# Expert loop, TensorE queue: one shared unit body with short branches for the tail work, in place of one full copy per tail count

A Trainium2 kernel in raw Bass, reviewed for correctness before it was run.

## The reference

~~~python
import math
import jax, jax.numpy as jnp
from jax import lax
import numpy as np
D_MODEL = 1024
BATCH = 1
SEQ = 1024
DEPTH = 1
N_MEM = 256
D_MIX = D_MODEL
D_RNN = D_MIX // 2
RNN_HEADS = 8
RNN_HEAD_DIM = D_RNN // RNN_HEADS
CONV_WIDTH = 4
LRU_C = 8.0
D_POOL = D_MIX // 4
POOL_WINDOWS = (2, 4, 8, 16)
POOL_GROUPS = len(POOL_WINDOWS)
POOL_GROUP_DIM = D_POOL // POOL_GROUPS
MAX_WINDOW = max(POOL_WINDOWS)
D_XATTN = D_MIX // 4
XATTN_HEADS = 4
XATTN_HEAD_DIM = D_XATTN // XATTN_HEADS
D_IN = 2 * D_RNN + D_POOL + D_XATTN
N_EXPERTS = 32
TOP_K = 4
D_FF = D_MODEL
SWIGLU_ALPHA = 1.702
SWIGLU_LIMIT = 7.0
MOE_BLOCK = 128
RMS_EPS = 1e-6
kernel_name = "hymba_rglru_pool_memxattn_moe"
def rmsnorm(x, g):
    xf = x.astype(jnp.float32)
    y = xf * lax.rsqrt(jnp.mean(xf * xf, axis=-1, keepdims=True) + RMS_EPS)
    return (y * g.astype(jnp.float32)).astype(x.dtype)
def causal_depthwise_conv(u, w, b):
    y = lax.conv_general_dilated(
        u, w[:, None, :].astype(u.dtype), window_strides=(1,),
        padding=[(CONV_WIDTH - 1, 0)],
        dimension_numbers=("NWC", "WIO", "NWC"),
        feature_group_count=u.shape[-1])
    return y + b.astype(u.dtype)
def rg_lru(u, w_a, b_a, w_i, b_i, lam):
    B, S, C = u.shape
    uh = u.reshape(B, S, RNN_HEADS, RNN_HEAD_DIM)
    r = jax.nn.sigmoid(jnp.einsum("bshi,hij->bshj", uh, w_a).reshape(B, S, C) + b_a)
    i = jax.nn.sigmoid(jnp.einsum("bshi,hij->bshj", uh, w_i).reshape(B, S, C) + b_i)
    log_a = -LRU_C * r.astype(jnp.float32) * jax.nn.softplus(-lam.astype(jnp.float32))
    a = jnp.exp(log_a)
    mult = jnp.sqrt(jnp.maximum(-jnp.expm1(2.0 * log_a), 0.0))
    is_start = (jnp.arange(S) == 0)[None, :, None]
    mult = jnp.where(is_start, 1.0, mult)
    bx = mult * (i * u).astype(jnp.float32)
    def combine(left, right):
        a1, b1 = left
        a2, b2 = right
        return a1 * a2, a2 * b1 + b2
    _, h = lax.associative_scan(combine, (a, bx), axis=1)
    return h.astype(u.dtype)
def multiscale_pool(u, w_pool, scale):
    B, S, _ = u.shape
    uf = u.astype(jnp.float32).reshape(B, S, POOL_GROUPS, POOL_GROUP_DIM)
    csum = jnp.cumsum(uf, axis=1)
    cpad = jnp.pad(csum, ((0, 0), (MAX_WINDOW, 0), (0, 0), (0, 0)))
    pos = jnp.arange(1, S + 1, dtype=jnp.float32)[None, :, None]
    outs = []
    for g, w in enumerate(POOL_WINDOWS):
        prev = cpad[:, MAX_WINDOW - w: MAX_WINDOW - w + S, g]
        mean = (csum[:, :, g] - prev) / jnp.minimum(pos, float(w))
        outs.append(mean - uf[:, :, g])
    d = jnp.stack(outs, axis=2).astype(u.dtype)
    y = jnp.einsum("bsgi,gij->bsgj", d, w_pool).reshape(B, S, D_POOL)
    return y * scale
def memory_cross_attention(q, mem_n, w_mem_kv):
    B, S, _ = q.shape
    kv = mem_n @ w_mem_kv
    k, v = jnp.split(kv, 2, axis=-1)
    qh = q.reshape(B, S, XATTN_HEADS, XATTN_HEAD_DIM)
    kh = k.reshape(B, -1, XATTN_HEADS, XATTN_HEAD_DIM)
    vh = v.reshape(B, -1, XATTN_HEADS, XATTN_HEAD_DIM)
    s = jnp.einsum("bshd,bmhd->bhsm", qh, kh).astype(jnp.float32) * (XATTN_HEAD_DIM ** -0.5)
    p = jax.nn.softmax(s, axis=-1).astype(vh.dtype)
    o = jnp.einsum("bhsm,bmhd->bshd", p, vh)
    return o.reshape(B, S, D_XATTN)
def moe_ffn(x, w_router, b_router, w_gu, b_gu, w_down, b_down):
    B, S, D = x.shape
    T = B * S
    TK = T * TOP_K
    xt = x.reshape(T, D)
    logits = (xt @ w_router + b_router).astype(jnp.float32)
    top_vals, top_idx = lax.top_k(logits, TOP_K)
    gates = jax.nn.softmax(top_vals, axis=-1)
    flat_e = top_idx.reshape(-1).astype(jnp.int32)
    flat_tok = jnp.arange(TK, dtype=jnp.int32) // TOP_K
    order = jnp.argsort(flat_e, stable=True)
    sorted_e = flat_e[order]
    sorted_tok = flat_tok[order]
    sorted_gate = gates.reshape(-1)[order]
    counts = jnp.bincount(flat_e, length=N_EXPERTS)
    padded = ((counts + MOE_BLOCK - 1) // MOE_BLOCK) * MOE_BLOCK
    pad_end = jnp.cumsum(padded)
    pad_start = pad_end - padded
    start = jnp.cumsum(counts) - counts
    dest = pad_start[sorted_e] + (jnp.arange(TK, dtype=jnp.int32) - start[sorted_e])
    n_blocks = (TK + N_EXPERTS * (MOE_BLOCK - 1) + MOE_BLOCK - 1) // MOE_BLOCK
    n_pad = n_blocks * MOE_BLOCK
    buf_tok = jnp.full((n_pad,), T, jnp.int32).at[dest].set(sorted_tok)
    buf_gate = jnp.zeros((n_pad,), jnp.float32).at[dest].set(sorted_gate)
    block_start = jnp.arange(n_blocks, dtype=jnp.int32) * MOE_BLOCK
    block_e = jnp.minimum(jnp.searchsorted(pad_end, block_start, side="right"), N_EXPERTS - 1)
    xpad = jnp.concatenate([xt, jnp.zeros((1, D), xt.dtype)], axis=0)
    def expert_block(args):
        e, tok = args
        xb = xpad[tok]
        gu = xb @ w_gu[e] + b_gu[e]
        g, up = jnp.split(gu, 2, axis=-1)
        g = jnp.minimum(g, SWIGLU_LIMIT)
        up = jnp.clip(up, -SWIGLU_LIMIT, SWIGLU_LIMIT)
        glu = g * jax.nn.sigmoid(g * SWIGLU_ALPHA)
        return ((up + 1.0) * glu) @ w_down[e] + b_down[e]
    yb = lax.map(expert_block, (block_e, buf_tok.reshape(n_blocks, MOE_BLOCK)))
    y = yb.reshape(n_pad, D) * buf_gate[:, None].astype(yb.dtype)
    out = jnp.zeros((T + 1, D), yb.dtype).at[buf_tok].add(y)[:T]
    return out.reshape(B, S, D)
def setup_inputs(seed: int = 0) -> dict:
    key = jax.random.key(seed)
    ks = jax.random.split(key, 24)
    f32 = jnp.float32
    L = DEPTH
    def nrm(k, shape, scale):
        return jax.random.normal(k, shape, f32) * scale
    a_c = jax.random.uniform(ks[9], (L, D_RNN), f32, 0.9, 0.999)
    a0 = a_c ** (1.0 / LRU_C)
    lru_lambda = jnp.log(a0) - jnp.log1p(-a0)
    return {
        "x": nrm(ks[0], (BATCH, SEQ, D_MODEL), 1.0),
        "mem": nrm(ks[1], (BATCH, N_MEM, D_MODEL), 1.0),
        "norm_mix_g": 1.0 + nrm(ks[2], (L, D_MODEL), 0.02),
        "w_in": nrm(ks[3], (L, D_MODEL, D_IN), D_MODEL ** -0.5),
        "conv_w": nrm(ks[4], (L, CONV_WIDTH, D_RNN), CONV_WIDTH ** -0.5),
        "conv_b": nrm(ks[5], (L, D_RNN), 0.01),
        "w_rg_a": nrm(ks[6], (L, RNN_HEADS, RNN_HEAD_DIM, RNN_HEAD_DIM), RNN_HEAD_DIM ** -0.5),
        "b_rg_a": nrm(ks[7], (L, D_RNN), 0.01),
        "w_rg_i": nrm(ks[8], (L, RNN_HEADS, RNN_HEAD_DIM, RNN_HEAD_DIM), RNN_HEAD_DIM ** -0.5),
        "b_rg_i": nrm(ks[10], (L, D_RNN), 0.01),
        "lru_lambda": lru_lambda,
        "w_pool": nrm(ks[11], (L, POOL_GROUPS, POOL_GROUP_DIM, POOL_GROUP_DIM), POOL_GROUP_DIM ** -0.5),
        "pool_scale": 1.0 + nrm(ks[12], (L, D_POOL), 0.1),
        "mem_norm_g": 1.0 + nrm(ks[13], (L, D_MODEL), 0.02),
        "w_mem_kv": nrm(ks[14], (L, D_MODEL, 2 * D_XATTN), D_MODEL ** -0.5),
        "w_out": nrm(ks[15], (L, D_MIX, D_MODEL), D_MIX ** -0.5),
        "norm_ffn_g": 1.0 + nrm(ks[16], (L, D_MODEL), 0.02),
        "w_router": nrm(ks[17], (L, D_MODEL, N_EXPERTS), D_MODEL ** -0.5),
        "b_router": nrm(ks[18], (L, N_EXPERTS), 0.01),
        "w_gu": nrm(ks[19], (L, N_EXPERTS, D_MODEL, 2 * D_FF), D_MODEL ** -0.5),
        "b_gu": nrm(ks[20], (L, N_EXPERTS, 2 * D_FF), 0.01),
        "w_down": nrm(ks[21], (L, N_EXPERTS, D_FF, D_MODEL), D_FF ** -0.5),
        "b_down": nrm(ks[22], (L, N_EXPERTS, D_MODEL), 0.01),
        "final_norm_g": 1.0 + nrm(ks[23], (D_MODEL,), 0.02),
    }
def reference(x, mem, norm_mix_g, w_in, conv_w, conv_b, w_rg_a, b_rg_a, w_rg_i, b_rg_i,
              lru_lambda, w_pool, pool_scale, mem_norm_g, w_mem_kv, w_out, norm_ffn_g,
              w_router, b_router, w_gu, b_gu, w_down, b_down, final_norm_g):
    for l in range(DEPTH):
        h = rmsnorm(x, norm_mix_g[l])
        proj = h @ w_in[l]
        u_rnn = proj[..., :D_RNN]
        g_rnn = proj[..., D_RNN:2 * D_RNN]
        u_pool = proj[..., 2 * D_RNN:2 * D_RNN + D_POOL]
        q_mem = proj[..., 2 * D_RNN + D_POOL:]
        y_rnn = rg_lru(causal_depthwise_conv(u_rnn, conv_w[l], conv_b[l]),
                       w_rg_a[l], b_rg_a[l], w_rg_i[l], b_rg_i[l], lru_lambda[l])
        y_rnn = y_rnn * jax.nn.gelu(g_rnn)
        y_pool = multiscale_pool(u_pool, w_pool[l], pool_scale[l])
        y_mem = memory_cross_attention(q_mem, rmsnorm(mem, mem_norm_g[l]), w_mem_kv[l])
        mixed = jnp.concatenate([y_rnn, y_pool, y_mem], axis=-1)
        x = x + mixed @ w_out[l]
        x = x + moe_ffn(rmsnorm(x, norm_ffn_g[l]), w_router[l], b_router[l],
                        w_gu[l], b_gu[l], w_down[l], b_down[l])
    return rmsnorm(x, final_norm_g)
_drawn_inputs = setup_inputs
def setup_inputs(seed=0):
    import zlib
    import numpy as np
    out = dict(_drawn_inputs(seed))
    spreads = {}
    factors = {'b_rg_a': 52.001,
     'b_rg_i': 31.595,
     'mem_norm_g': 4.605,
     'b_gu': 8.0,
     'b_down': 8.0,
     'final_norm_g': 8.448,
     'b_router': 2.97}
    for name, (base, spread) in spreads.items():
        noise = np.random.default_rng([zlib.crc32(name.encode()), seed]).standard_normal(out[name].shape)
        drawn = base * np.exp(spread * noise) if base else spread * noise
        out[name] = __import__('jax').numpy.asarray(drawn.astype(out[name].dtype))
    for name, factor in factors.items():
        out[name] = (out[name] * factor).astype(out[name].dtype)
    return out
~~~

## The kernel before

This version passed the check below.

Parts that the change does not touch are left out, as marked.

~~~python
import math
import concourse.bass as bass
import numpy as np
from concourse import mybir
from contextlib import ExitStack
F32 = mybir.dt.float32
F32R = mybir.dt.float32r
I32 = mybir.dt.int32
U32 = mybir.dt.uint32
ALU = mybir.AluOpType
ACT = mybir.ActivationFunctionType
AX = mybir.AxisListType
P = 128
SEQ, D = 1024, 1024
TT, KT = SEQ // P, D // P
HALF = 512
N_MEM = 256
MT = N_MEM // P
D_RNN, D_POOL, D_XATTN = 512, 256, 256
D_IN = 2 * D_RNN + D_POOL + D_XATTN
RT, PT_ = D_RNN // P, D_POOL // P
CONV = 4
POOL_WINDOWS = (2, 4, 8, 16)
PAD = max(POOL_WINDOWS)
HEADS, HD = 4, 64
E, TOPK = 32, 4
FF = D
EPS = 1e-6
LRU_C = 8.0
SWIGLU_ALPHA, SWIGLU_LIMIT = 1.702, 7.0
GLU_TOP = SWIGLU_LIMIT / (1.0 + math.exp(-SWIGLU_ALPHA * SWIGLU_LIMIT))
TAIL, TAILS = 32, 2
UNIT = P + TAIL * TAILS
UNITS_PER_E = -(-SEQ // UNIT)
CAP = UNITS_PER_E * UNIT
ROWS_ALL = E * CAP
LISTS = ROWS_ALL // P // 3
DUMP = P
ROWS = SEQ + DUMP
NP = KT + KT // 2
PIECE = 2 * FF
QUARTER = FF // 4
RAW = 4
RING = 6
LAST = 3
BIAS_ROWS = 4
V_CONVW, V_CONVB, V_BA, V_BI, V_LAM, V_PS, V_GMIX, V_GMEM, V_N = 0, 16, 20, 24, 28, 32, 34, 42, 50
# ... lines 48 to 52 left out
def mixer_phase(nc, dram, scratch, shared):
    ctx = ExitStack()
    with ctx:
        start = {"raw": shared["raw_start"]}
        def sb(name, shape, dt=F32):
            tensor = ctx.enter_context(nc.sbuf_tensor(name, shape, dt))
# ... lines 59 to 62 left out
        def sem(name):
            return ctx.enter_context(nc.semaphore(name))
# ... lines 65 to 173 left out
        NORMED = TT + MT
# ... lines 175 to 182 left out
        NPROJ = D_IN // P
        PROJ = [c for r in range(RT) for c in (r, RT + r)] + [2 * RT, 2 * RT + 1, 2 * RT + 2, 2 * RT + 3]
        N_POOL, N_Q = 2 * RT, 2 * RT + 2
# ... lines 186 to 191 left out
        AHEAD = 1
        SHARED = TT - AHEAD
        K_PARTS = [slice(0, RT), slice(RT, RT + PT_), slice(RT + PT_, KT)]
# ... lines 195 to 277 left out
        def _(pool):
# ... lines 279 to 298 left out
            pool.iota(iota_e[:, :], [[1, E]], base=0, channel_multiplier=0,
                      allow_small_or_imprecise_dtypes=True).then_inc(consts, 1)
            pool.iota(iota_p[:, :], [[0, 1]], base=0, channel_multiplier=1,
                      allow_small_or_imprecise_dtypes=True).then_inc(consts, 1)
            pool.iota(tokid[:, :], [[P, TT]], base=0, channel_multiplier=1).then_inc(consts, 1)
            for j in range(PT_):
                pool.iota(inv_w[:, j, :], [[1, PAD]], base=1, channel_multiplier=0,
                          allow_small_or_imprecise_dtypes=True).then_inc(consts, 1)
            pool.iota(run[:, :], [[CAP, E]], base=0, channel_multiplier=0,
                      allow_small_or_imprecise_dtypes=True).then_inc(consts, 1)
            pool.memset(blockdiag[:, :, :], 0.0).then_inc(pool_step, 1)
            pool.wait_ge(pool_step, 4)
# ... lines 311 to 334 left out
            pool.memset(pick_in[:, :, :], 1.0).then_inc(const_set, 1)
            pool.memset(bias[:, 0:QUARTER], 0.0).then_inc(const_set, 1)
            pool.memset(bias[:, QUARTER:], 1.0).then_inc(const_set, 1)
            pool.wait_ge(const_set, 6)
            for q in range(4):
                pool.memset(bias[32 * q:32 * q + 1, :], float(q % 2)).then_inc(const_set, 1)
            pool.wait_ge(const_set, 10)
            mine = pick_in[:, 1, :].rearrange("p (q s) -> p q s", q=4)
# ... lines 343 to 357 left out
        def _(act):
# ... lines 359 to 422 left out
            def gate_values(c):
# ... lines 424 to 426 left out
                nc.scalar.activation(r_f, bank(4, 2).rearrange("p b n -> p (b n)"), ACT.Sigmoid,
                                     bias=vec[:, V_BA + c:V_BA + c + 1]).then_inc(sig_done, 1)
                nc.scalar.activation(i_f, bank(6, 2).rearrange("p b n -> p (b n)"), ACT.Sigmoid,
                                     bias=vec[:, V_BI + c:V_BI + c + 1]).then_inc(sig_done, 1)
                act.wait_ge(sig_done, 2 * c + 1)
                nc.scalar.activation(m_t, r_f, ACT.Tanh, scale=lam[:, 7, c:c + 1]).then_inc(tanh_done, 1)
# ... lines 433 to 505 left out
            act.wait_ge(const_set, 12)
            nc.scalar.activation(shared["pick"][:, :, :], pick_in[:, :, :], ACT.Copy).then_inc(pick_done, 1)
            g_evac(0)
            w_in_hi(3)
# ... lines 510 to 592 left out
        def _(dve):
# ... lines 594 to 598 left out
            V = nc.vector
# ... lines 600 to 727 left out
            W = PAD + SEQ
# ... lines 729 to 779 left out
            def norm(t):
# ... lines 781 to 787 left out
                V.scalar_tensor_tensor(h2[i], x2[i], rs2[:, i:i + 1], g2_row, ALU.mult, ALU.mult).then_inc(h2_done, 1)
            def pick(t):
                dve.wait_ge(logits_ready, t + 1)
                link(V.tensor_tensor(logits[:, :], bank(6)[:, 0, P:P + E], b_r_row[:, :], ALU.add))
# ... lines 792 to 888 left out
        def _(pe):
            T = nc.tensor
# ... lines 891 to 960 left out
            def pool_map(j):
# ... lines 962 to 966 left out
                for h in range(2):
                    T.matmul(bank(6 + h)[:, 0, :], blockdiag[:, 2 * RT + j, :], pool_d[:, h * HALF:(h + 1) * HALF],
                             start=True, stop=True).then_inc(pool_ready, 1)
            def scores(t):
                if t == 0:
# ... lines 972 to 1084 left out
            def fold_parts(t):
# ... lines 1086 to 1088 left out
                else:
                    pe.wait_ge(consts, 9)
                T.matmul(bank(6)[:, 0, P:P + E], part, fold[:, :], start=True, stop=True).then_inc(logits_ready, 1)
            def rank(t):
                pe.wait_ge(mask_done, t + 1)
# ... lines 1094 to 1096 left out
                T.matmul(bank(7)[:, 0, 0:E], lower[:, :], mask[:, :], start=True, stop=True)
                T.matmul(bank(7)[:, 0, E:2 * E], ones[:, :], mask[:, :], start=True, stop=True).then_inc(rank_ready, 1)
            first_out_project()
            for t in range(1, TT):
# ... lines 1101 to 1130 left out
def expert_phase(nc, dram, scratch, shared, out):
    ctx = ExitStack()
    with ctx:
        def sb(name, shape, dt=F32):
            return ctx.enter_context(nc.sbuf_tensor(name, shape, dt))
        def sem(name):
            return ctx.enter_context(nc.semaphore(name))
# ... lines 1138 to 1194 left out
        GATE_UP = (0, 2 * HALF, HALF, 3 * HALF)
        BANK_TAIL, BANK_DOWN = 4, 6
# ... lines 1197 to 1202 left out
        def n_units(eng):
            return eng.value_load(utab[0:1, 3 * P:3 * P + 1], min_val=1, max_val=E + TOPK * SEQ // UNIT)
        def per_tails(eng, tails, emit):
            with eng.If(tails < 1):
                emit(0)
# ... lines 1208 to 1213 left out
        def _(sp):
            n = n_units(sp)
            def load_bias(expert):
                for q in range(4):
                    sp.dma_start(bias_rows[32 * q + 1:32 * q + 1 + BIAS_ROWS, :],
                                 scratch["bias"][bass.ds(expert, 1), q].rearrange("a r n -> (a r) n")).then_inc(bias_in, 16)
            first = unit_value(sp, 0, 0, E - 1)
            load_bias(first)
            for p in range(RAW, RING):
                load_piece(sp, dram, shared, first, p)
            with sp.Fori(0, n) as u:
                expert = unit_value(sp, 0, u, E - 1)
                after = unit_value(sp, 0, u + 1, E - 1)
                for j in range(RING, RING + NP):
                    if j == RING + 2:
                        hold(sp, bias_done, u + 1, held["sp"])
                        load_bias(after)
                    hold(sp, raw_used[j // RING - 1], RING * u + j % RING + 1, held["sp"])
                    hold(sp, lo_done, NP * u + j - RING + 1, held["sp"])
                    if j < NP:
                        load_piece(sp, dram, shared, expert, j)
                    else:
                        with sp.If(u + 1 < n):
                            load_piece(sp, dram, shared, after, j - NP)
                        with sp.Else():
                            i = j - NP
                            if i == 0:
# ... lines 1241 to 1255 left out
        def _(pool):
            n = n_units(pool)
            def load_lists(main, tail, row0, signal):
                pool.dma_start(main[:, :], scratch["table"][bass.ds(row0, P), :]).then_inc(signal, 16)
                pool.dma_start(tail[:, :], scratch["table"][bass.ds(row0 + P, TAILS * TAIL), :]).then_inc(signal, 16)
            def gather(tails):
                pool.indirect_dma_start(
                    out=x_rows[:, :], out_offset=None, in_=scratch["h2"],
                    in_offset=bass.IndirectOffsetOnAxis(ap=next_list[:, 0:1], axis=0)).then_inc(x_in, 16)
                def rest(rows):
                    if rows:
                        pool.indirect_dma_start(
                            out=x_tail[0:rows, :], out_offset=None, in_=scratch["h2"],
                            in_offset=bass.IndirectOffsetOnAxis(ap=next_tail[0:rows, 0:1], axis=0)).then_inc(x_in, 16)
                    else:
                        pool.dma_start(stand_in[:, 0, :], scratch["table"][0:1, :]).then_inc(x_in, 16)
                per_tails(pool, tails, lambda t: rest(t * TAIL))
            def lists_next(u):
                load_lists(next_list, next_tail, unit_value(pool, 1, u, ROWS_ALL - UNIT), next_in)
# ... lines 1275 to 1282 left out
            for i in range(2):
                pool.dma_start(stand_in[:, 1, :], scratch["table"][0:1, :]).then_inc(added, 16)
                pool.wait_ge(added, 16 * (i + 1))
            pool.wait_ge(x_in, 32)
            lists_next(1)
            pool.wait_ge(next_in, 64)
            pool.wait_ge(xT_ready, 2)
            pool.wait_ge(xT_tail_ready, 1)
            gather(unit_value(pool, 2, 1, TAILS))
            pool.wait_ge(x_in, 64)
            lists_next(2)
            with pool.Fori(0, n) as u:
                tails = unit_value(pool, 2, u, TAILS)
                hold(pool, xT_ready, 2 * u + 4, held["pool"])
                hold(pool, xT_tail_ready, u + 2, held["pool"])
                with pool.If(u + 1 < n):
                    hold(pool, next_in, 32 * u + 96, held["pool"])
                    gather(unit_value(pool, 2, u + 2, TAILS))
                    hold(pool, y_gated, u + 2, held["pool"])
                    pool.indirect_dma_start(
                        out=scratch["acc"], out_offset=bass.IndirectOffsetOnAxis(ap=this_list[:, 0:1], axis=0),
                        in_=y[:, :], in_offset=None, compute_op=ALU.add).then_inc(added, 16)
                    hold(pool, y_tail_gated, u + 1, held["pool"])
                    def add_rest(rows):
                        if rows:
                            pool.indirect_dma_start(
                                out=scratch["acc"], out_offset=bass.IndirectOffsetOnAxis(ap=this_tail[0:rows, 0:1], axis=0),
                                in_=y_tail[0:rows, :], in_offset=None, compute_op=ALU.add).then_inc(added, 16)
                        else:
                            pool.dma_start(stand_in[:, 1, :], scratch["table"][0:1, :]).then_inc(added, 16)
                    per_tails(pool, tails, lambda t: add_rest(t * TAIL))
                    hold(pool, x_in, 32 * u + 96, held["pool"])
                    lists_next(u + 3)
                    hold(pool, added, 32 * u + 64, held["pool"])
                    lists_this(u + 1)
            hold(pool, next_in, 32 * n + 64, held["pool"])
            pool.iota(x_rows[:, :], [[1, SEQ]], base=0, channel_multiplier=0,
                      allow_small_or_imprecise_dtypes=True).then_inc(token_no_set, 1)
        @block.scalar
        def _(act):
            n = n_units(act)
            S = nc.scalar
            def split_hi(j):
                S.activation(w_hi[:, j % RING, :], raw(j % RING), ACT.Copy).then_inc(hi_done, 1)
            def x_hi(item, half):
                act.wait_ge(xT_ready, item + 1)
                S.activation(xT[:, 4 * half:4 * half + 4, 0, :], rows_transposed(1 + 2 * half), ACT.Copy).then_inc(xT_hi_done, 1)
            def x_tail_copy(turn, tails):
                def emit(t):
                    if t:
                        act.wait_ge(xT_tail_ready, turn)
                        S.activation(xT_tail[:, :, 0:t * TAIL],
                                     ps[:, 0, :].rearrange("p (k s) -> p k s", k=KT)[:, :, 0:t * TAIL], ACT.Copy)\
                            .then_inc(xT_tail_done, 1)
                    else:
                        act.sem_inc(xT_tail_done, 1)
                per_tails(act, tails, emit)
            def round_bias(turn):
                act.wait_ge(bias_in, 64 * turn)
                S.activation(bias[:, :], bias_rows[:, :], ACT.Copy).then_inc(bias_done, 1)
            act.sem_inc(y_gated, 1)
            S.activation(gatesT[:, :], ps[0:3 * E, 2, 0:3 * P], ACT.Copy)
            act.preload_act_table(ACT.Gelu_apprx_sigmoid)
# ... lines 1346 to 1352 left out
            for j in range(RAW, RING):
                act.wait_ge(raw_in[j], 16)
                split_hi(j)
            with act.Fori(0, n) as u:
                tails = unit_value(act, 2, u, TAILS)
                tails_next = unit_value(act, 2, u + 1, TAILS)
                def refill(j):
                    def emit():
                        act.wait_ge(mm_done, NP * u + j - RING + 1)
                        act.wait_ge(raw_in[j % RING], 16 * NP // RING * u + 16 * (j // RING + 1))
                        split_hi(j)
                    if j < NP:
                        emit()
                    else:
                        with act.If(u + 1 < n):
                            emit()
                def gated(half):
                    act.wait_ge(gu_ready, 3 * u + 1 + 2 * half)
                    if half:
                        act.wait_ge(h_done, 2 * u + 1)
# ... lines 1373 to 1376 left out
                def gate_y():
                    act.wait_ge(mm_done, NP * (u + 1))
                    act.wait_ge(this_in, 32 * (u + 1))
                    act.wait_ge(added, 32 * u + 32)
                    S.activation(y[:, :], ps[:, BANK_DOWN:BANK_DOWN + 2, :].rearrange("p b n -> p (b n)"), ACT.Copy,
                                 scale=this_list[:, 1:2].bitcast(F32)).then_inc(y_gated, 1)
                def unit(t):
                    for j in range(RING, RING + 3):
                        refill(j)
                    if t:
                        act.wait_ge(raw_used[1], RING * u + KT - RING)
                        S.activation(glu_tail[:, 0:t, :], ps[:, BANK_TAIL:BANK_TAIL + t, 0:QUARTER],
                                     ACT.Gelu_apprx_sigmoid).then_inc(glu_tail_done, 1)
                    else:
                        act.sem_inc(glu_tail_done, 1)
                    refill(RING + 3)
                    if t:
                        act.wait_ge(hT_tail_ready, u + 1)
                        for g in range(t):
                            last = S.activation(hT_tail[:, :, g, :].rearrange("p (q j) s -> p j q s", q=4),
                                                ps[:, BANK_TAIL + g, 0:2 * P].rearrange("p (j q s) -> p j q s", j=2, q=4),
                                                ACT.Copy)
                        last.then_inc(hT_tail_done, 1)
                    else:
                        act.sem_inc(hT_tail_done, 1)
                    round_bias(u + 2)
                    gated(0)
# ... lines 1404 to 1413 left out
                    if t:
                        act.wait_ge(raw_used[1], RING * (u + 1))
                        act.wait_ge(added, 32 * u + 32)
                        for g in range(t):
                            for h in range(2):
                                last = S.activation(y_tail[g * TAIL:(g + 1) * TAIL, h * HALF:(h + 1) * HALF],
                                                    ps[2 * h * TAIL:(2 * h + 1) * TAIL, BANK_TAIL + g, :], ACT.Copy)
                        last.then_inc(y_tail_even, 1)
                    else:
                        act.sem_inc(y_tail_even, 1)
                    refill(NP + 3)
                    x_tail_copy(u + 2, tails_next)
                    refill(NP + 4)
                    gate_y()
                    refill(NP + 5)
                    if t:
                        act.wait_ge(y_tail_folded, u + 2)
                        S.activation(y_tail[0:t * TAIL, :], y_tail[0:t * TAIL, :], ACT.Copy,
                                     scale=this_tail[0:t * TAIL, 1:2].bitcast(F32)).then_inc(y_tail_gated, 1)
                    else:
                        act.sem_inc(y_tail_gated, 1)
                per_tails(act, tails, unit)
            act.wait_ge(y_gated, n + 1)
            S.activation(y_hi, y[:, :], ACT.Copy).then_inc(hi_done, 1)
            act.preload_act_table(ACT.Sqrt)
# ... lines 1439 to 1446 left out
        def _(dve):
            V = nc.vector
            n = n_units(dve)
            LOW, TOP = 1.0 - SWIGLU_LIMIT, 1.0 + SWIGLU_LIMIT
            def split_lo(j, before):
                dve.wait_ge(hi_done, before + j + 1)
                V.tensor_tensor(w_lo[:, j % RING, :], raw(j % RING), w_hi[:, j % RING, :].bitcast(F32),
                                ALU.subtract).then_inc(lo_done, 1)
            def x_lo(item, half):
                dve.wait_ge(xT_hi_done, item + 1)
                part = xT[:, 4 * half:4 * half + 4, :, :]
                V.tensor_tensor(part[:, :, 1, :], rows_transposed(1 + 2 * half), part[:, :, 0, :].bitcast(F32), ALU.subtract)\
                    .then_inc(xT_lo_done, 1)
            dve.sem_inc(y_tail_folded, 1)
            for j in range(RAW):
                split_lo(j, 0)
            x_lo(0, 0)
            x_lo(1, 1)
            for j in range(RAW, RING):
                split_lo(j, 0)
            with dve.Fori(0, n) as u:
                tails = unit_value(dve, 2, u, TAILS)
                def refill(j):
                    if j < NP:
                        split_lo(j, NP * u)
                    else:
                        with dve.If(u + 1 < n):
                            split_lo(j, NP * u)
                def product(half):
                    if half:
                        dve.wait_ge(mm_done, NP * u + KT)
                    else:
                        dve.wait_ge(gu_ready, 3 * u + 2)
                    V.tensor_scalar(hid[:, half, :], ps[:, 1 + 2 * half, :], LOW, TOP, ALU.max, ALU.min).then_inc(up_done, 1)
                    dve.wait_ge(up_done, 2 * u + half + 1)
# ... lines 1482 to 1484 left out
                def h_lo(half):
                    dve.wait_ge(hT_hi_done, 2 * u + half + 1)
                    part = hT[:, 4 * half:4 * half + 4, :, :]
                    V.tensor_tensor(part[:, :, 1, :], rows_transposed(2 * half), part[:, :, 0, :].bitcast(F32), ALU.subtract)\
                        .then_inc(hT_lo_done, 1)
                def unit(t):
                    if t == 0:
                        dve.wait_ge(y_tail_folded, u + 1)
                        dve.sem_inc(y_tail_folded, 1)
                    for j in range(RING, RING + 2):
                        refill(j)
                    if t:
                        dve.wait_ge(glu_tail_done, u + 1)
                        V.tensor_scalar(hid_tail[:, 0:t, :], ps[:, BANK_TAIL:BANK_TAIL + t, QUARTER:2 * QUARTER], LOW, TOP,
                                        ALU.max, ALU.min).then_inc(up_tail_done, 1)
                        dve.wait_ge(up_tail_done, u + 1)
                        V.scalar_tensor_tensor(hid_tail[:, 0:t, :], glu_tail[:, 0:t, :], GLU_TOP, hid_tail[:, 0:t, :],
                                               ALU.min, ALU.mult).then_inc(h_tail_done, 1)
                    else:
                        dve.sem_inc(up_tail_done, 1)
                        dve.sem_inc(h_tail_done, 1)
                    for j in range(RING + 2, RING + 4):
                        refill(j)
# ... lines 1508 to 1520 left out
                    for g in range(t):
                        for h in range(2):
                            at = y_tail[g * TAIL:(g + 1) * TAIL, h * HALF:(h + 1) * HALF]
                            last = V.tensor_tensor(at, ps[(2 * h + 1) * TAIL:(2 * h + 2) * TAIL, BANK_TAIL + g, :], at, ALU.add)
                    if t:
                        last.then_inc(y_tail_folded, 1)
                    refill(NP + 3)
                    refill(NP + 4)
                    refill(NP + 5)
                per_tails(dve, tails, unit)
            rows = TAILS * TAIL
            dve.wait_ge(this_in, 32 * n)
            V.tensor_copy(token[:, 0:1], this_list[:, 0:1]).then_inc(token_done, 1)
            V.tensor_copy(token[0:rows, 1:2], this_tail[:, 0:1]).then_inc(token_done, 1)
            dve.wait_ge(token_done, 2)
            dve.wait_ge(token_no_set, 1)
            dve.wait_ge(raw_used[1], RING * n)
            V.tensor_scalar(hot, x_rows[:, :], token[:, 0:1], None, ALU.is_equal).then_inc(hot_done, 1)
            V.tensor_scalar(hot_tail, x_rows[0:rows, :], token[0:rows, 1:2], None, ALU.is_equal).then_inc(hot_done, 1)
            def add(t):
                dve.wait_ge(acc_in[t // 2], 16)
# ... lines 1542 to 1544 left out
            dve.wait_ge(hi_done, NP * n + 1)
            V.tensor_tensor(y_lo, y[:, :], y_hi.bitcast(F32), ALU.subtract).then_inc(lo_done, 1)
            add(0)
            add(1)
# ... lines 1549 to 1560 left out
        def _(pe):
            T = nc.tensor
            n = n_units(pe)
            def transpose_x(half):
# ... lines 1565 to 1567 left out
                last.then_inc(xT_ready, 1)
            def transpose_x_tail(tails):
                rows = TAILS * TAIL
                with pe.If(tails > 0):
                    for k in range(KT):
                        last = T.transpose(ps[:, 0, k * rows:(k + 1) * rows], x_tail[:, k * P:(k + 1) * P],
                                           ident[0:rows, 0:rows])
                    last.then_inc(xT_tail_ready, 1)
                with pe.Else():
                    pe.sem_inc(xT_tail_ready, 1)
                    pe.sem_inc(raw_used[0], RING)
            pe.wait_ge(x_in, 32)
            transpose_x(0)
            transpose_x(1)
            transpose_x_tail(unit_value(pe, 2, 0, TAILS))
            with pe.Fori(0, n) as u:
                tails = unit_value(pe, 2, u, TAILS)
                tails_next = unit_value(pe, 2, u + 1, TAILS)
                def products(out, xs, k, hi_w, lo_w, first, end):
                    hi, lo = xs[:, k, 0, :], xs[:, k, 1, :]
                    T.matmul(out, hi, hi_w, start=first, stop=False)
                    T.matmul(out, hi, lo_w, start=False, stop=False)
                    return T.matmul(out, lo, hi_w, start=False, stop=end)
                def gate_up(b, k):
                    cols = slice(GATE_UP[b], GATE_UP[b] + HALF)
                    return products(ps[:, b, :], xT, k, w_hi[:, k % RING, cols], w_lo[:, k % RING, cols], k == 0, k == KT - 1)
                def gate_up_tail(k, t):
                    pe.wait_ge(raw_in[k % RING], 32 * u + 16 * (k // RING + 1))
                    piece = interleaved(raw(k % RING))
                    for g in range(t):
                        for q in range(4):
                            last = T.matmul(ps[q * TAIL:(q + 1) * TAIL, BANK_TAIL + g, :].rearrange("p (a n) -> p a n", a=2),
                                            xT_tail[:, k, g * TAIL:(g + 1) * TAIL], piece[:, :, q, :],
                                            start=False, stop=(k == KT - 1))
                    last.then_inc(raw_used[k // RING], 1)
                def transpose_h(half):
                    pe.wait_ge(h_done, 2 * u + half + 1)
                    for k in range(4):
                        last = T.transpose(ps[:, 2 * half, k * P:(k + 1) * P], hid[:, half, k * P:(k + 1) * P], ident[:, :])
                    last.then_inc(hT_ready, 1)
                def transpose_h_tail(t):
                    pe.wait_ge(h_tail_done, u + 1)
                    for g in range(t):
                        for j in range(2):
                            last = T.transpose(ps[:, BANK_TAIL + g, j * P:(j + 1) * P], hid_tail[:, g, j * P:(j + 1) * P],
                                               ident[:, :])
                    last.then_inc(hT_tail_ready, 1)
                def down(p):
                    rows = [w[:, p % RING, :].rearrange("p (k n) -> p k n", k=2) for w in (w_hi, w_lo)]
                    pe.wait_ge(lo_done, NP * u + p + 1)
                    for i in range(2):
                        k = 2 * (p - KT) + i
                        for c in range(2):
                            cols = slice(c * HALF, (c + 1) * HALF)
                            last = products(ps[:, BANK_DOWN + c, :], hT, k, rows[0][:, i, cols], rows[1][:, i, cols],
                                            k == 0, k == KT - 1)
                    last.then_inc(mm_done, 1)
                def down_tail(p, t):
                    pe.wait_ge(raw_in[p % RING], 32 * u + 16 * (p // RING + 1))
                    piece = raw(p % RING).rearrange("p (k n) -> p k n", k=2)
                    for g in range(t):
                        for h in range(2):
                            for e in range(2):
                                last = T.matmul(ps[(2 * h + e) * TAIL:(2 * h + e + 1) * TAIL, BANK_TAIL + g, :],
                                                hT_tail[:, 2 * (p - KT) + e, g, :], piece[:, e, h * HALF:(h + 1) * HALF],
                                                start=(p == KT), stop=(p == NP - 1))
                    last.then_inc(raw_used[1], 1)
                def unit(t):
                    if t:
                        pe.wait_ge(xT_tail_done, u + 1)
                    pe.wait_ge(xT_lo_done, 2 * u + 2)
                    for k in range(KT - LAST):
                        pe.wait_ge(lo_done, NP * u + k + 1)
                        for b in range(4):
                            last = gate_up(b, k)
                        last.then_inc(mm_done, 1)
                        if k == 0 and t:
                            pe.wait_ge(bias_done, u + 1)
                            pe.wait_ge(y_tail_folded, u + 1)
                            for g in range(t):
                                T.matmul(ps[:, BANK_TAIL + g, :], pick[:, 1, :], bias[:, :], start=True, stop=False)
                            for j in range(RING):
                                gate_up_tail(j, t)
                        if k == 1:
                            pe.wait_ge(bias_done, u + 1)
                            for b in range(4):
                                rows = slice(32 * b, 32 * b + 3)
                                T.matmul(ps[:, b, :], pick[rows, 0, :], bias[rows, :], start=False, stop=False)
                            if t == 0:
                                pe.wait_ge(y_tail_folded, u + 1)
                                pe.sem_inc(raw_used[1], RING)
                                pe.sem_inc(hT_tail_ready, 1)
                        if k == 2 and t:
                            for j in range(RING, KT):
                                gate_up_tail(j, t)
                        if k == 4 and t:
                            transpose_h_tail(t)
                    pe.wait_ge(lo_done, NP * u + KT)
                    for b in range(4):
                        for k in range(KT - LAST, KT):
                            last = gate_up(b, k)
                            if b == 3:
                                last.then_inc(mm_done, 1)
                                if k == KT - LAST:
                                    transpose_h(0)
                        if b < 3:
                            last.then_inc(gu_ready, 1)
                        if b == 1 and t:
                            pe.wait_ge(hT_tail_done, u + 1)
                            for p in range(KT, NP):
                                down_tail(p, t)
                    pe.wait_ge(x_in, 32 * (u + 2))
                    transpose_x(0)
                    pe.wait_ge(y_gated, u + 1)
                    pe.wait_ge(hT_lo_done, 2 * u + 1)
                    down(KT)
                    transpose_h(1)
                    down(KT + 1)
                    transpose_x(1)
                    pe.wait_ge(hT_lo_done, 2 * u + 2)
                    down(KT + 2)
                    transpose_x_tail(tails_next)
                    down(KT + 3)
                per_tails(pe, tails, unit)
            def last_sums(t):
                for g, tiles in enumerate(((0, 1, 2), (3, 4, 5), (6, 7))):
                    if g == 0:
                        pe.wait_ge(last_bias_in, 48)
                        pe.wait_ge(xT_tail_done, n + 1)
                        pe.wait_ge(xT_lo_done, 2 * n + 2)
                        pe.wait_ge(y_tail_folded, n + 1)
                    else:
                        pe.wait_ge(biased, tiles[-1] - 3)
                    for h in range(2):
                        for r, tile in enumerate(tiles):
                            T.matmul(ps[:, 2 * (tile % 4) + h, :], gatesT[r * E:(r + 1) * E, g * P:(g + 1) * P],
                                     b_down[r * E:(r + 1) * E, h * HALF:(h + 1) * HALF], start=True, stop=False)
                    if g == 0:
                        pe.wait_ge(hot_done, 2)
                        pe.wait_ge(y_gated, n + 1)
                        if t:
                            pe.wait_ge(y_tail_gated, n)
                    for tile in tiles:
                        if tile == 1:
                            pe.wait_ge(lo_done, NP * n + 1)
                        for h in range(2):
                            half, mine = slice(h * HALF, (h + 1) * HALF), slice(tile * P, (tile + 1) * P)
                            if t:
                                T.matmul(ps[:, 2 * (tile % 4) + h, :], hot_tail[0:t * TAIL, mine], y_tail[0:t * TAIL, half],
                                         start=False, stop=False)
                            out = ps[:, 2 * (tile % 4) + h, :]
                            if tile == 0:
                                last = T.matmul(out, hot[:, mine].bitcast(F32), y[:, half], start=False, stop=True)
                            else:
                                T.matmul(out, hot[:, mine], y_hi[:, half], start=False, stop=False)
                                last = T.matmul(out, hot[:, mine], y_lo[:, half], start=False, stop=True)
                        last.then_inc(sum_ready, 1)
            per_tails(pe, unit_value(pe, 2, n - 1, TAILS), last_sums)
def hymba_moe_kernel(nc, dram, out):
    scratch = {
        "h2": nc.dram_tensor("h2_rows", (ROWS, D), F32, kind="Internal").ap(),
        "acc": nc.dram_tensor("acc_rows", (ROWS, D), F32, kind="Internal").ap(),
        "bias": nc.dram_tensor("bias_rows", (E, 4, BIAS_ROWS, HALF), F32, kind="Internal").ap(),
        "table": nc.dram_tensor("token_lists", (ROWS_ALL, 2), I32, kind="Internal").ap(),
    }
    with ExitStack() as ctx:
        raw = ctx.enter_context(nc.sbuf_tensor("raw_weights", [P, RAW, PIECE], F32))
        shared = {
            "raw_all": raw,
            "raw_start": nc.sbuf_base - RAW * PIECE * 4,
            "raw": lambda j: raw[:, j, :],
            "utab": ctx.enter_context(nc.sbuf_tensor("unit_table", [1, 4 * P], I32)),
            "ident": ctx.enter_context(nc.sbuf_tensor("ident", [P, P], F32)),
            "ps": ctx.enter_context(nc.psum_tensor("ps", [P, 8, HALF], F32)),
            "bias_rows": ctx.enter_context(nc.sbuf_tensor("bias_rows_sb", [P, HALF], F32)),
            "pick": ctx.enter_context(nc.sbuf_tensor("pick", [P, 2, P], F32R)),
            "gates": ctx.enter_context(nc.sbuf_tensor("gates", [P, TT, E], F32)),
            "raw_in": [ctx.enter_context(nc.semaphore(f"raw_in{i}")) for i in range(RING)],
# ... lines 1746 to 1748 left out
_INS = ["x", "mem", "norm_mix_g", "w_in", "conv_w", "conv_b", "w_rg_a", "b_rg_a", "w_rg_i", "b_rg_i",
        "lru_lambda", "w_pool", "pool_scale", "mem_norm_g", "w_mem_kv", "w_out", "norm_ffn_g",
        "w_router", "b_router", "w_gu", "b_gu", "w_down", "b_down", "final_norm_g"]
def kernel(**inputs):
# ... lines 1753 to 1755 left out
    from concourse.bass_utils import run_bass_kernel_spmd as _run
    nc = _bacc.Bacc("TRN2", target_bir_lowering=False, num_devices=1)
    arrays, dram = {}, {}
    for name in _INS:
        a = _np.ascontiguousarray(inputs[name])
        arrays[f"in_{name}"] = a
        dram[name] = nc.dram_tensor(f"in_{name}", a.shape, _mybir.dt.from_np(a.dtype), kind="ExternalInput").ap()
    out = nc.dram_tensor("out_rows", (1, SEQ, D), _mybir.dt.float32, kind="ExternalOutput").ap()
# ... lines 1764 to 1767 left out
~~~

## The change

The TensorE program of the expert loop held three complete copies of a unit's body, one for each tail count of 0, 1 or 2. This version emits the main-row matmuls, transposes and down projection once. Only the tail pieces branch on `tails`, through `with_tails` and `per_tails`. The instruction stream becomes much shorter, while the order of the matmuls and the semaphore totals of each unit are meant to stay as they were.

~~~diff
--- before.py
+++ after.py
@@ -1631,65 +1631,75 @@
                                 last = T.matmul(ps[(2 * h + e) * TAIL:(2 * h + e + 1) * TAIL, BANK_TAIL + g, :],
                                                 hT_tail[:, 2 * (p - KT) + e, g, :], piece[:, e, h * HALF:(h + 1) * HALF],
                                                 start=(p == KT), stop=(p == NP - 1))
                     last.then_inc(raw_used[1], 1)
-                def unit(t):
+                def with_tails(emit):
+                    with pe.If(tails > 0):
+                        with pe.If(tails < 2):
+                            emit(1)
+                        with pe.Else():
+                            emit(2)
+                def first_pieces_tail(t):
+                    pe.wait_ge(xT_tail_done, u + 1)
+                    pe.wait_ge(bias_done, u + 1)
+                    pe.wait_ge(y_tail_folded, u + 1)
+                    for g in range(t):
+                        T.matmul(ps[:, BANK_TAIL + g, :], pick[:, 1, :], bias[:, :], start=True, stop=False)
+                    for j in range(RING):
+                        gate_up_tail(j, t)
+                def later_pieces_tail(t):
                     if t:
-                        pe.wait_ge(xT_tail_done, u + 1)
-                    pe.wait_ge(xT_lo_done, 2 * u + 2)
-                    for k in range(KT - LAST):
-                        pe.wait_ge(lo_done, NP * u + k + 1)
+                        for j in range(RING, KT):
+                            gate_up_tail(j, t)
+                    else:
+                        pe.wait_ge(y_tail_folded, u + 1)
+                        pe.sem_inc(raw_used[1], RING)
+                        pe.sem_inc(hT_tail_ready, 1)
+                def down_pieces_tail(t):
+                    pe.wait_ge(hT_tail_done, u + 1)
+                    for p in range(KT, NP):
+                        down_tail(p, t)
+                pe.wait_ge(xT_lo_done, 2 * u + 2)
+                for k in range(KT - LAST):
+                    pe.wait_ge(lo_done, NP * u + k + 1)
+                    for b in range(4):
+                        last = gate_up(b, k)
+                    last.then_inc(mm_done, 1)
+                    if k == 0:
+                        with_tails(first_pieces_tail)
+                    if k == 1:
+                        pe.wait_ge(bias_done, u + 1)
                         for b in range(4):
-                            last = gate_up(b, k)
-                        last.then_inc(mm_done, 1)
-                        if k == 0 and t:
-                            pe.wait_ge(bias_done, u + 1)
-                            pe.wait_ge(y_tail_folded, u + 1)
-                            for g in range(t):
-                                T.matmul(ps[:, BANK_TAIL + g, :], pick[:, 1, :], bias[:, :], start=True, stop=False)
-                            for j in range(RING):
-                                gate_up_tail(j, t)
-                        if k == 1:
-                            pe.wait_ge(bias_done, u + 1)
-                            for b in range(4):
-                                rows = slice(32 * b, 32 * b + 3)
-                                T.matmul(ps[:, b, :], pick[rows, 0, :], bias[rows, :], start=False, stop=False)
-                            if t == 0:
-                                pe.wait_ge(y_tail_folded, u + 1)
-                                pe.sem_inc(raw_used[1], RING)
-                                pe.sem_inc(hT_tail_ready, 1)
-                        if k == 2 and t:
-                            for j in range(RING, KT):
-                                gate_up_tail(j, t)
-                        if k == 4 and t:
-                            transpose_h_tail(t)
-                    pe.wait_ge(lo_done, NP * u + KT)
-                    for b in range(4):
-                        for k in range(KT - LAST, KT):
-                            last = gate_up(b, k)
-                            if b == 3:
-                                last.then_inc(mm_done, 1)
-                                if k == KT - LAST:
-                                    transpose_h(0)
-                        if b < 3:
-                            last.then_inc(gu_ready, 1)
-                        if b == 1 and t:
-                            pe.wait_ge(hT_tail_done, u + 1)
-                            for p in range(KT, NP):
-                                down_tail(p, t)
-                    pe.wait_ge(x_in, 32 * (u + 2))
-                    transpose_x(0)
-                    pe.wait_ge(y_gated, u + 1)
-                    pe.wait_ge(hT_lo_done, 2 * u + 1)
-                    down(KT)
-                    transpose_h(1)
-                    down(KT + 1)
-                    transpose_x(1)
-                    pe.wait_ge(hT_lo_done, 2 * u + 2)
-                    down(KT + 2)
-                    transpose_x_tail(tails_next)
-                    down(KT + 3)
-                per_tails(pe, tails, unit)
+                            rows = slice(32 * b, 32 * b + 3)
+                            T.matmul(ps[:, b, :], pick[rows, 0, :], bias[rows, :], start=False, stop=False)
+                    if k == 2:
+                        per_tails(pe, tails, later_pieces_tail)
+                    if k == 4:
+                        with_tails(transpose_h_tail)
+                pe.wait_ge(lo_done, NP * u + KT)
+                for b in range(4):
+                    for k in range(KT - LAST, KT):
+                        last = gate_up(b, k)
+                        if b == 3:
+                            last.then_inc(mm_done, 1)
+                            if k == KT - LAST:
+                                transpose_h(0)
+                    if b < 3:
+                        last.then_inc(gu_ready, 1)
+                    if b == 1:
+                        with_tails(down_pieces_tail)
+                pe.wait_ge(x_in, 32 * (u + 2))
+                transpose_x(0)
+                pe.wait_ge(y_gated, u + 1)
+                pe.wait_ge(hT_lo_done, 2 * u + 1)
+                down(KT)
+                transpose_h(1)
+                down(KT + 1)
+                transpose_x(1)
+                pe.wait_ge(hT_lo_done, 2 * u + 2)
+                down(KT + 2)
+                transpose_x_tail(tails_next)
+                down(KT + 3)
             def last_sums(t):
                 for g, tiles in enumerate(((0, 1, 2), (3, 4, 5), (6, 7))):
                     if g == 0:
                         pe.wait_ge(last_bias_in, 48)
~~~

## The check

The check is the build for the chip, then a run in the instruction-level simulator with its race detector on. The run must end, and the outputs must be finite and agree with the reference within bounds. The ways it can end:

A. it passes
B. a data race: two accesses to the same memory (SBUF, PSUM or DRAM) that nothing orders, a PSUM bank conflict among them
C. a semaphore race: a wait that different increments can meet, or an increment or clear that is not ordered with a wait and can change what the wait sees
D. deadlock or hang: instructions wait on each other for ever, whether the build finds the cycle, the simulator stops, or the run times out
E. NaN or inf turns up in an output or on the way
F. wrong values: finite, but they differ from the reference by more than the check allows
G. a read of memory that was never written or still holds another tile's data, or an access out of bounds
H. the build refuses the kernel: no space, an operand or instruction that the hardware rules do not allow, or a check of the builder such as low-precision accumulation
I. the chip stops the program with an error

## The review, before the run

**Riskiest place: bank 0 at the start of a unit.**

At the end of unit u-1, `transpose_x_tail(tails_next)` writes `ps[:, 0, k * rows:(k + 1) * rows]`. With `rows` = 64 and eight k, that fills all 512 columns of bank 0. ScalarE reads them in `x_tail_copy` (`ps[:, 0, :].rearrange(...)`) and then raises `xT_tail_done`. The first matmul of unit u, `gate_up(0, 0)`, overwrites the same bank with `start=True`.

The old body began with `if t: pe.wait_ge(xT_tail_done, u + 1)`. That wait protected the later read of `xT_tail`, and it also protected bank 0. It now sits in `first_pieces_tail`, which runs after all four `gate_up(b, 0)`.

What remains between the tail transposes and `gate_up(0, 0)`:

- `down(KT + 3)` waits `lo_done >= NP * (u-1) + 12`, which is a piece of the old unit.
- `xT_lo_done >= 2 * u + 2` covers `x_lo`, and through it ScalarE's `x_hi`. After the `y_tail_even` block the ScalarE unit shows only refills, `x_tail_copy`, `gate_y` and the tail scaling. Both `x_hi` calls therefore come before `x_tail_copy`, so this wait does not cover the copy.
- `lo_done >= NP * u + 1` is met by VectorE's `refill(NP)` of unit u-1, which needs ScalarE's `split_hi(NP)`. ScalarE's order is `refill(NP)`, …, `refill(NP + 3)`, `x_tail_copy(u + 2, tails_next)`, `refill(NP + 4)`. Only `lo_done >= NP * u + 5`, the wait at k = 4, would imply the copy.
- `y_gated >= u + 1` would also imply it, but TensorE waits for that only before `down(KT)`.

So nothing orders ScalarE's read of bank 0 before TensorE's write. The delay is plausible too: ScalarE can be held in `refill(NP + 3)` for raw piece 3 of the next unit while TensorE needs only piece 0. The Trainium skill's PSUM page says two engines on one bank and quadrant at once is a collision, with wrong data for the reader.

`last_sums` shows the rule kept elsewhere: it waits `xT_tail_done, n + 1` before it starts a group in bank 0.

The case is reached whenever a unit has `tails > 0`, meaning an expert with more than 128 tokens. The mean is 4096 / 32 = 128, so many units qualify.

**Other points checked**

- `raw_used[0]`: six per unit, from `gate_up_tail(0..5)` or from the `Else` of `transpose_x_tail`. Unchanged.
- `raw_used[1]`: with tails, two from pieces 6 and 7 plus four from `down_tail`; without tails, `sem_inc(raw_used[1], RING)`. Six either way.
- The no-tail increments move from k = 1 to k = 2. Piece 2 of unit u was loaded under `raw_used[1]` of unit u-1, so no cycle arises. The guard `y_tail_folded >= u + 1` still precedes them.
- `hT_tail_ready`: one per unit on both paths, and ScalarE waits for it only when t is nonzero.
- `mm_done`: 5 + 3 + 4 = 12 = NP per unit. `gu_ready`: three per unit.
- The reads of `xT_tail` in `gate_up_tail` still come after `xT_tail_done`, `bias_done` and `y_tail_folded`, so the stationary operand itself is safe.
- Banks 4 and 5: the bias matmul opens each group with `start=True`, the pieces follow in the same order, and the transpose and down groups are unchanged.
- Banks 1 and 3: their `x_lo` readers are covered by `xT_lo_done`.
- Branches: `with_tails` emits nothing for 0, `emit(1)` below 2 and `emit(2)` otherwise. `later_pieces_tail` handles 0 through `per_tails`.
- Python scoping: the helpers have their own `last` and `rows`, so hoisting those names is harmless.
- Shapes, dtypes and numerics are unchanged.

The least trustworthy place is the late `pe.wait_ge(xT_tail_done, u + 1)` in `first_pieces_tail`, against `gate_up(0, 0)` above it.

Chances: A 7%, B 83%, C 3%, D 2%, E 0.5%, F 3%, G 0.5%, H 0.5%, I 0.5%.

Forecast: B.

## The result

The version failed with a data race.

~~~text
PsumBankConflict: PSUM bank conflict (core 0): PE WRITE(ps) and the earlier Activation READ(ps) both use PSUM bank 0, partitions 0-31, and nothing orders them: the earlier instruction is Activation instruction #253 and engine PE is only synchronized with Activation instructions through #250. Two engines may not access one 2048-byte PSUM bank within the same 32-partition quadrant at the same time, reads included and whether or not their bytes overlap (here partitions 0-127 on Activation and 0-127 on PE): the bank is one single-ported RAM per partition and the hardware does not arbitrate. On trn2 the NEFF runs to completion and NRT reports TRAINIUM_NC_ERROR_TYPE_PSUM_COLLISION (NRT_EXEC_COMPLETED_WITH_ERR, code 1004), a colliding read can return corrupted data and a colliding Activation or DVE write is mostly dropped; measured for every pairing of a PE write, an Activation read or write and a DVE read or write in one block, clean across quadrants and across banks. Order the two with a semaphore wait, or put them on different banks. (neuron-cc's scheduler fences such pairs, in a pass concourse does not run; Tile serializes the accesses to each PSUM bank.)
Prior Instruction I-4304 : ACT Activation wait:S[xT_tail_ready]>=R[Activation_tmp_4205] out=[dt.float32@xT_tail_set:[[512, 128], [64, 8], [1, 32]]] in=[dt.float32@ps_set:[[4096, 128], [64, 8], [1, 32]], 0, 1, 0] func=ActivationFunctionType.Copy  update:S[xT_tail_done]++1
Current Instruction I-5329 :  PE Matmult wait:S[lo_done]>=R[PE_tmp_5326] out=[dt.float32@ps_set:[[4096, 128], [1, 512]]] in=[dt.float32r@w_hi_set:[[12288, 128], [1, 512]], dt.float32r@xT_set:[[2048, 128], [1, 128]]] start_tensor_calc=True stop_tensor_calc=False tile_size=(128, 128) tile_position=(0, 0) 
~~~

## The repair

A later version passed the same check. Against the failing version:

~~~diff
--- before.py
+++ after.py
@@ -1633,37 +1633,37 @@
                                                 start=(p == KT), stop=(p == NP - 1))
                     last.then_inc(raw_used[1], 1)
                 def with_tails(emit):
                     with pe.If(tails > 0):
                         with pe.If(tails < 2):
                             emit(1)
                         with pe.Else():
                             emit(2)
                 def first_pieces_tail(t):
-                    pe.wait_ge(xT_tail_done, u + 1)
                     pe.wait_ge(bias_done, u + 1)
                     pe.wait_ge(y_tail_folded, u + 1)
                     for g in range(t):
                         T.matmul(ps[:, BANK_TAIL + g, :], pick[:, 1, :], bias[:, :], start=True, stop=False)
                     for j in range(RING):
                         gate_up_tail(j, t)
                 def later_pieces_tail(t):
                     if t:
                         for j in range(RING, KT):
                             gate_up_tail(j, t)
                     else:
                         pe.wait_ge(y_tail_folded, u + 1)
                         pe.sem_inc(raw_used[1], RING)
                         pe.sem_inc(hT_tail_ready, 1)
                 def down_pieces_tail(t):
                     pe.wait_ge(hT_tail_done, u + 1)
                     for p in range(KT, NP):
                         down_tail(p, t)
+                pe.wait_ge(xT_tail_done, u + 1)
                 pe.wait_ge(xT_lo_done, 2 * u + 2)
                 for k in range(KT - LAST):
                     pe.wait_ge(lo_done, NP * u + k + 1)
                     for b in range(4):
                         last = gate_up(b, k)
                     last.then_inc(mm_done, 1)
                     if k == 0:
                         with_tails(first_pieces_tail)
                     if k == 1:
~~~

## Which parts matter

Each of these was run through the same check:

- only the part of the repair at lines 1642 to 1642 (from `pe.wait_ge(xT_tail_done, u + 1)`) of the failing version: failed with a data race, as before
- only the part of the repair at lines 1661 to 1661 (from `pe.wait_ge(xT_lo_done, 2 * u + 2)`) of the failing version: passed the check

## Why

**The fault.** The change moved `pe.wait_ge(xT_tail_done, u + 1)` from the top of the old `unit(t)`, ahead of every matmul, into `first_pieces_tail`. That helper runs at k = 0 only after all four `gate_up(b, 0)`. Below the move, the first TensorE waits of a unit are `pe.wait_ge(xT_lo_done, 2 * u + 2)` and `pe.wait_ge(lo_done, NP * u + 1)`.

The wait had two jobs. One was to have `xT_tail` filled before `gate_up_tail` reads it, and the new place still does that. The other was to keep TensorE out of PSUM bank 0 until ScalarE had copied the transposed tail rows out of it.

**Order of events.** Near the end of a unit, just before `down(KT + 3)`, TensorE runs `transpose_x_tail(tails_next)`. It writes `ps[:, 0, k * rows:(k + 1) * rows]` with `rows` = 64 and k = 0..7, so all 512 columns of bank 0 are used.

ScalarE's `x_tail_copy` waits for `xT_tail_ready`, reads bank 0 and raises `xT_tail_done`. TensorE goes on to the next unit without waiting for that, and `gate_up(0, 0)` writes `ps[:, 0, :]` with `start=True`.

The message shows exactly this pair:

- The ScalarE instruction waits on `xT_tail_ready`, reads `ps` as `[64, 8], [1, 32]` and updates `xT_tail_done`. That is the copy with t = 1.
- The TensorE instruction waits on `lo_done`, writes 512 columns and has `start_tensor_calc=True`.

**Why the remaining waits do not help.** In ScalarE's code the copy stands between `refill(NP + 3)` and `refill(NP + 4)`. For u of at least 1, `lo_done >= NP * u + 1` needs only piece `NP` of the previous trip, whose `split_hi` comes before the copy. The first `lo_done` value that implies the copy is `NP * u + 5`, awaited at k = 4. `xT_lo_done` rests on `x_hi`, not on the tail copy. This agrees with the tool: TensorE is synchronised with Activation through #250, while the copy is #253.

**The repair.** It has two parts, and the runs separate them.

- Adding `pe.wait_ge(xT_tail_done, u + 1)` before `pe.wait_ge(xT_lo_done, 2 * u + 2)` passed alone. It is the cure. The increment is attached to the copy itself, so once the wait is met the read of bank 0 has completed.
- Deleting the wait in `first_pieces_tail` failed alone with the same race. With the new wait in place the old one repeats it, so the deletion is tidying.

The new wait orders the two accesses; it does not merely hide them from the check. It may stand outside any branch because ScalarE raises the count on both paths: a tail of 0 runs `act.sem_inc(xT_tail_done, 1)`. It is slightly stricter than the original, which waited only with t nonzero.

**Not settled.** The evidence does not tell which trip raised the message. The copy's wait value is a register, which suggests the copy inside the loop (`u + 2`) and not one before it. ScalarE lines 1346 to 1352 and 1404 to 1413 are left out, so instructions #250 to #253 cannot be matched one by one to code. The check stopped at the missing order, so it is not shown whether any output value was wrong.

## On a chip

It can do harm on a chip. The Trainium skill's PSUM page says a TensorE write and a ScalarE read of one bank and quadrant at the same time raise an error and mostly give the reader wrong data, and by the code a matmul that arrives first also overwrites the tail rows before they are copied. Whether the two actually overlap depends on timing, which nothing shown measures.

## The review in hindsight

The forecast was right, and it named the pair of instructions that the tool reported. The deciding step was to treat the moved wait as guarding two things: "That wait protected the later read of `xT_tail`, and it also protected bank 0." The review then tested each remaining wait with numbers, down to the first one that would imply the copy, `lo_done >= NP * u + 5`.

The comparison with `last_sums`, which keeps the same wait before it starts groups in bank 0, pointed to the repair that passed.

The argument was worked only for a unit that follows another; entry into the first trip was not traced. The remark that ScalarE can be held in `refill(NP + 3)` makes a real overlap plausible, but no run shows it. The race needed only the missing order.

## What to carry to other kernels

When a wait moves later, list every buffer that its semaphore releases, the PSUM bank the signalling instruction read as well as the tile it wrote, and find the first access to each after the move. If some other wait is supposed to cover the gap, place its producer and the guarded instruction in the producing engine's code order, and compute the count that first implies the guarded one; an increment made by a sequencer instruction such as `sem_inc`, with no wait or drain before it that covers an earlier engine instruction, does not show that that instruction has completed. Before a wait is taken out of a branch, check that the producer raises the semaphore on every path, as the zero-tail `sem_inc` does here, and that no such increment depends on work that comes after the wait.
